# A change to a kernel

A Trainium2 kernel in raw Bass. Each change is traced through the code before it is run; then its result is given, and at the end why.

## The inputs

From the reference program:

~~~python
D_MODEL = 1024
BATCH = 1
SEQ = 1024
DEPTH = 1
CHUNK = 64
Q_BLOCK = 128
SGU_CHUNK = 128
HEAD_DIM = 64
D_ATTN = D_MODEL // 2
N_ATTN_HEADS = D_ATTN // HEAD_DIM
D_SGU = D_MODEL // 2
SGU_GROUP_DIM = 64
N_SGU_GROUPS = D_SGU // SGU_GROUP_DIM
D_MIX = D_ATTN + D_SGU
D_IN = 3 * D_ATTN + N_ATTN_HEADS + 2 * D_SGU
D_FF = -(-8 * D_MODEL // (3 * 256)) * 256
EPS = 1e-6
D_MIX_2 = D_MODEL
SC_WIDTH = D_MIX_2 // 4
SC_GROUPS = 4
SC_KERNEL = 3
GDN_WIDTH = D_MIX_2 // 2
GDN_HEADS = 4
GDN_HEAD_DIM = GDN_WIDTH // GDN_HEADS
GDN_CONV = 4
GDN_CHUNK = 64
SB_WIDTH = D_MIX_2 - SC_WIDTH - GDN_WIDTH
SB_HEADS = 4
SB_HEAD_DIM = SB_WIDTH // SB_HEADS
SB_BLOCK = 128
D_FF_2 = 256 * ((8 * D_MODEL // 3 + 255) // 256)
FFN_CONV = 3
NORM_EPS = 1e-6
SPLIT_SIZES = (SC_WIDTH, SC_WIDTH, SC_WIDTH,
               GDN_WIDTH, GDN_WIDTH, GDN_WIDTH, GDN_WIDTH, GDN_HEADS, GDN_HEADS,
               SB_WIDTH, SB_WIDTH, SB_WIDTH)
_drawn_inputs = setup_inputs
def setup_inputs(seed=0):
    out = dict(first_inputs(seed))
    for name, value in second_inputs(seed + 1).items():
        if name != "x":
            out[name + "_2"] = value
    return out
def setup_inputs(seed=0):
    import zlib
    import numpy as np
    out = dict(_drawn_inputs(seed))
    spreads = {}
    factors = {'sgu_ln_g': 3.972,
     'sgu_ln_b': 8.0,
     'w_gdn_norm_2': 8.0,
     'w_norm_ffn_2': 4.312,
     'w_norm_final_2': 2.784}
    for name, (base, spread) in spreads.items():
        noise = np.random.default_rng([zlib.crc32(name.encode()), seed]).standard_normal(out[name].shape)
        drawn = base * np.exp(spread * noise) if base else spread * noise
        out[name] = __import__('jax').numpy.asarray(drawn.astype(out[name].dtype))
    for name, factor in factors.items():
        out[name] = (out[name] * factor).astype(out[name].dtype)
    return out
~~~

## The kernel

This version passes the check below. Parts that the changes do not touch are left out, as marked.

~~~python
from contextlib import ExitStack
import concourse.bass as bass
from concourse import mybir
ALU = mybir.AluOpType
ACT = mybir.ActivationFunctionType
AX = mybir.AxisListType.X
F32 = mybir.dt.float32
F32R = mybir.dt.float32r
BF16 = mybir.dt.bfloat16
P = 128
S = 1024
D = 1024
NT = S // P
KD = D // P
HALF = 512
NB = 8
EPS = 1e-6
NEG = -1e30
# ... lines 19 to 29 left out
def setup(nc, ctx, a):
    m = Machine()
    m.nc, m.ctx, m.a = nc, ctx, a
    m.at = lambda name, shape, off, dt=F32: nc.alloc_sbuf_tensor_at(name, shape, dt, offset=BASE + int(off * KB))
# ... lines 34 to 36 left out
    m.xt_hi = m.at("xt_hi", [P, KD, S], 32, F32R)
    m.xt_lo = m.at("xt_lo", [P, KD, S], 64, F32R)
# ... lines 39 to 43 left out
    m.cols = m.at("cols", [P, 240], 205)
# ... lines 45 to 51 left out
    m.sem = lambda name: ctx.enter_context(nc.semaphore(name))
# ... lines 53 to 58 left out
ROW = {"mix_norm_g": 0, "out_norm_g": 8, "ffn_norm_g": 16, "w_norm_mix_2": 24, "w_norm_ffn_2": 32,
# ... lines 60 to 79 left out
def split_slice(m, pool, n, r, u, fresh):
    zeros = m.zero[:, 0:1].to_broadcast([P, HALF])
# ... lines 82 to 88 left out
def split_into(m, pool, n, raw, hi, lo):
    u = n % RING
    pool.wait_ge(m.loaded[u], 16 * (n // RING) + 16)
    pool.tensor_tensor(hi[:, u, :], raw[:, u, :], m.zero[:, 0:1].to_broadcast([P, HALF]), ALU.add).then_inc(m.hi_done, 1)
# ... lines 93 to 100 left out
    sem = m.dve_step if name == "dve" else m.act_step
# ... lines 102 to 111 left out
def chunk_products(m, pe, base, chunk, token_major, wait_bank=None):
    for k in range(KD):
        u = k % RING
        pe.wait_ge(m.split, base + k + 1)
        for b in range(NB):
            if k == 0 and wait_bank is not None:
                wait_bank(b)
            if token_major:
                col, tok = slice(0, HALF), slice(b * P, (b + 1) * P)
                pairs = [(m.xt_hi, m.w_hi), (m.xt_hi, m.w_lo), (m.xt_lo, m.w_hi)]
                pairs = [(x[:, k, tok], w[:, u, col]) for x, w in pairs]
            else:
                h, n = b // 4, b % 4
                col, tok = slice(n * P, (n + 1) * P), slice(h * HALF, (h + 1) * HALF)
                pairs = [(m.w_hi, m.xt_hi), (m.w_hi, m.xt_lo), (m.w_lo, m.xt_hi)]
# ... lines 127 to 138 left out
def first_stage(m, x_sb, zu, zv, v, q, k_, sp_f, csum, sums_dram, w_sT):
# ... lines 140 to 145 left out
    ss, rs = m.at("x_ss", [P, NT], 14), m.at("x_rstd", [P, NT], 14.0625)
    big_hi, big_lo = m.at("first_hi", [P, 4, HALF], 184, F32R), m.at("first_lo", [P, 4, HALF], 192, F32R)
    lng, lnb = m.at("ln_g", [P, 512], 0), m.at("ln_b", [P, 512], 2)
    wf = m.at("w_f", [P, KD, 8], 12)
# ... lines 150 to 155 stand in the diff
    sq_d, rdone, scl = (m.sem(n) for n in ("x_square_dve", "x_rstd_done", "x_scaled_done"))
    turned, t_hi, t_lo = m.sem("x_turned"), m.sem("x_hi"), m.sem("x_lo")
    evac, f_split, f_done, f_evac = m.sem("p1_evac"), m.sem("f_split"), m.sem("f_done"), m.sem("f_evac")
    summed, sums_out = m.sem("gates_summed"), m.sem("gate_sums_out")
    lnr, stat_done = m.sem("ln_rstd_done"), m.sem("ln_stat")
    cols = [1544, 1544 + 512, 1024, 0, 512]
# ... lines 162 to 168 left out
    with nc.Block() as block:
        @block.sync
        def _(sp):
# ... lines 172 to 187 left out
            sp.dma_start(lng[:, :], a["sgu_ln_g"].to_broadcast([P, 512])).then_inc(in_small, 16)
            sp.dma_start(lnb[:, :], a["sgu_ln_b"].to_broadcast([P, 512])).then_inc(in_small, 16)
# ... lines 190 to 193 left out
            for c in range(1, 5):
                load_slices(m, sp, 0, 8 * c, 8, lambda j, u: (
                    m.w_raw[:, u, :], w[bass.ds((j * RING + u) * P, P), cols[c]:cols[c] + HALF]))
                if c == 1:
                    sp.wait_ge(summed, 1)
# ... lines 199 to 204 stand in the diff
            pool.memset(m.ident[:, :], 0.0).then_inc(made, 1)
            pool.wait_ge(made, 2)
            pool.affine_select(out=m.ident[:, :], in_=m.ident[:, :], compare_op=ALU.not_equal, fill=1.0,
# ... lines 208 to 216 left out
            zeros = m.zero[:, 0:1].to_broadcast([P, HALF])
# ... lines 218 to 224 left out
            pool.tensor_tensor(wf_hi[:, :, :], wf[:, :, :], m.zero[:, 0:1].unsqueeze(2).to_broadcast([P, KD, 8]), ALU.add).then_inc(f_split, 1)
# ... lines 226 to 229 left out
        def _(pe):
# ... lines 231 to 246 left out
            for h in range(2):
                for k in range(KD):
# ... lines 249 to 253 left out
                    for b in range(4 * h, 4 * h + 4):
                        if h and k == 0:
                            pe.wait_ge(t_lo, 9 + b)
                        tok = slice(b * P, (b + 1) * P)
                        pe.matmul(m.psum[b][:, :], m.xt_hi[:, k, tok], hi, start=k == 0, stop=False)
                        pe.matmul(m.psum[b][:, :], m.xt_hi[:, k, tok], lo, start=False, stop=False)
                        mm = pe.matmul(m.psum[b][:, :], m.xt_lo[:, k, tok], hi, start=False, stop=k == KD - 1)
# ... lines 261 to 268 left out
            for h in range(2):
                tok = slice(h * HALF, (h + 1) * HALF)
                pe.wait_ge(evac, h + 1)
                for k in range(KD):
                    pe.matmul(m.psum[h][0:8, :], wf_hi[:, k, :], m.xt_hi[:, k, tok], start=k == 0, stop=False)
                    pe.matmul(m.psum[h][0:8, :], wf_hi[:, k, :], m.xt_lo[:, k, tok], start=False, stop=False)
                    mm = pe.matmul(m.psum[h][0:8, :], wf_lo[:, k, :], m.xt_hi[:, k, tok], start=False, stop=k == KD - 1)
# ... lines 276 to 291 left out
        def _(act):
# ... lines 293 to 313 left out
            def high(h, k):
                n = 8 * h + k
                act.wait_ge(turned, n + 1)
                act.activation(m.xt_hi[:, k, h * HALF:(h + 1) * HALF], m.psum[4 + n % 4][:, :], ACT.Identity,
# ... lines 318 to 357 left out
        def _(dve):
# ... lines 359 to 369 left out
            def low(h, k):
                n = 8 * h + k
                tok = slice(h * HALF, (h + 1) * HALF)
                dve.wait_ge(t_hi, n + 1)
                dve.scalar_tensor_tensor(m.xt_lo[:, k, tok], m.psum[4 + n % 4][:, :], m.cols[:, gcol + k:gcol + k + 1],
                                         m.xt_hi[:, k, tok].bitcast(F32), ALU.mult, ALU.subtract).then_inc(t_lo, 1)
# ... lines 376 to 384 left out
            for k in range(4):
                low(0, k)
            square(2)
            scale(2)
            for k in range(4, KD):
                low(0, k)
            square(3)
            scale(3)
            for k in range(KD):
                low(1, k)
# ... lines 395 to 422 left out
                    dve.tensor_scalar((q, k_)[c][:, n, h * HALF:(h + 1) * HALF], m.psum[b][:, :],
                                      (-(DH ** -0.5), 1.0)[c], None, ALU.mult).then_inc(evac, 1)
    m.slices += 40
    m.chunks += 5
def mix1_stage(m, zu, zv, v, q, k_, sums_dram, w_sT, w_out):
    lead, base = Machine(), m.slices
    cb = [m.at(f"gate_rows{i}", [P, 2, S], (20, 8)[i]) for i in range(2)]
    sc = m.at("scores", [P, 3, 2, S], 96)
    pt = [[m.at(f"probs_t_low{a}", [P, 4, HALF], 136 + 8 * a) for a in range(2)],
          [m.at(f"probs_t_high{a}", [P, 8, HALF], (48, 80)[a]) for a in range(2)]]
    attn = m.at("attn_t", [P, 2, HALF], 28)
    sq_acc, sq = m.at("attn_squares", [P, S], 0), m.at("attn_square", [P, HALF], 4)
    rb = m.at("inv_rows", [P, HALF], 16)
# ... lines 436 to 438 left out
    q_low, k_low = m.at("q_low", [P, 4, S], 168, F32R), m.at("k_low", [P, 4, S], 184, F32R)
    q_high = [None] + [m.at(f"q_high{i}", [P, S], (40, 44, 184)[i - 1], F32R) for i in (1, 2, 3)]
    k_high = [None] + [m.at(f"k_high{i}", [P, S], (72, 76, 188)[i - 1], F32R) for i in (1, 2, 3)]
# ... lines 442 to 444 left out
    go = ROW["out_norm_g"]
    units = [(hp, i) for hp in range(4) for i in (7, 6, 5, 4, 3, 2, 1, 0)]
# ... lines 447 to 466 left out
        return sum(1 for x in groups[:n + 1] if (x[2] == 0) == (which == "act"))
    in_cb, sgu, sgu_out = [m.sem(f"gate_rows_in{i}") for i in range(2)], m.sem("sgu"), m.sem("sgu_out")
    qk, scored, expd, turned = m.sem("qk"), m.sem("scored"), m.sem("probs"), m.sem("probs_turned")
# ... lines 470 to 481 stand in the diff
                  .then_inc(in_cb[hp % 2], 16)
            if hp == 2:
                sp.wait_ge(scored, at_piece[(15, 1, 1)] + 1)
# ... lines 485 to 489 left out
    def tensor(pe):
        def scores(u):
            hp, i = units[u]
            for c in banks_of(u):
# ... lines 494 to 497 left out
                tok = slice(i * P, (i + 1) * P)
                if hp:
                    pe.wait_ge(qk_parts, 4 * hp)
                    terms = [(q_high[hp][:, tok], k_high[hp][:, c0:c1]), (q_high[hp][:, tok], k_low[:, hp, c0:c1]),
                             (q_low[:, hp, tok], k_high[hp][:, c0:c1])]
                else:
                    terms = [(q[:, hp, tok], k_[:, hp, c0:c1])]
# ... lines 505 to 517 left out
        def turn(u, a):
            hp, i = units[u]
# ... lines 520 to 531 left out
        def values(hh, part):
            hp, high = hh // 2, 1 - hh % 2
# ... lines 534 to 545 left out
            for j in range(parts[part], parts[part + 1]):
                c0 = max(0, j - 4 * high) * P
                for a in range(2):
                    mm = pe.matmul(m.psum[6][64 * a:64 * a + 64, c0:HALF],
                                   v[:, j, (2 * hp + a) * DH:(2 * hp + a + 1) * DH], pt[high][a][:, j, c0:HALF],
# ... lines 551 to 553 left out
        def spread_rows(hh):
# ... lines 555 to 557 left out
            for w in range(4 * hh, 4 * hh + 4):
                iq = units[w][1] % 4
                for a in range(2):
                    mm = pe.matmul(m.psum[7][64 * a:64 * a + 64, iq * P:(iq + 1) * P],
                                   rl[:, 2 * w + a:2 * w + a + 1].to_broadcast([P, 64]), m.ident[:, :],
# ... lines 563 to 601 left out
            sgu_turn(n)
        for part in range(len(VALUE_SLOTS)):
            values(NU // 4 - 1, part)
        spread_rows(NU // 4 - 1)
# ... lines 606 to 612 stand in the diff
        elif bank == 4:
            pe.wait_ge(pta, copied(NG - 1, "act"))
        elif bank == 6:
            pe.wait_ge(attn_out, 8)
# ... lines 617 to 625 left out
    def vector(dve):
        def sgu_gate(g):
            dve.wait_ge(sgu, g + 1)
            dve.scalar_tensor_tensor(zu[:, :, g * 64:(g + 1) * 64],
                                     m.psum[6 + g % 2][:, :].rearrange("p (c d) -> p c d", c=NT),
                                     m.cols[:, ROW["b_s"] + g:ROW["b_s"] + g + 1],
                                     zu[:, :, g * 64:(g + 1) * 64], ALU.add, ALU.mult).then_inc(sgu_out, 1)
# ... lines 633 to 639 stand in the diff
            for c in banks_of(u):
                c0, c1 = width(u, c)
                for a in range(2):
                    n = at_piece[(u, a, c)]
                    dve.wait_ge(qk, n + 1)
                    final = c1 == (i + 1) * P
                    low = -10 * NEG
                    if c0:
                        dve.wait_ge(scored, n - 1)
                        low = m0[:, 2 * u + a:2 * u + a + 1]
                    to = mx if final else m0
                    dve.tensor_tensor_reduce(sc[:, u % 3, a, c0:c1], m.psum[2 * a + c][:, 0:c1 - c0],
                                             cb[hp % 2][:, a, c0:c1], 1.0, low, ALU.add, ALU.min,
                                             to[:, 2 * u + a:2 * u + a + 1]).then_inc(scored, 1)
        def copies(u, a):
            hp, i = units[u]
            if i >= 4:
                n = at_group[(u, a, 1)]
                dve.wait_ge(turned, n + 1)
                if hp:
                    dve.wait_ge(pv, 2 * hp - 1)
# ... lines 661 to 665 left out
        def out(hh):
            if hh >= 2:
                dve.wait_ge(a_lo, hh - 1)
                dve.wait_ge(a_hi, hh - 1)
                dve.wait_ge(a_sq, min(hh - 1, 8))
# ... lines 671 to 676 stand in the diff
            dve.wait_ge(s_hi, n + 1)
            dve.scalar_tensor_tensor(m.xt_lo[:, 4 + k, tok], m.psum[n % 4][:, :], m.cols[:, go + 4 + k:go + 5 + k],
                                     m.xt_hi[:, 4 + k, tok].bitcast(F32), ALU.mult, ALU.subtract).then_inc(s_lo, 1)
# ... lines 680 to 685 left out
        for u in range(NU):
# ... lines 687 to 699 left out
            if u == LAST + 3:
                inverse(NU // 4 - 1)
            if u % 4 == 3 and u > 4:
# ... lines 703 to 709 stand in the diff
        def exps(u, a):
            n = (units[u][1] + 1) * P
            act.wait_ge(scored, at_piece[(u, a, banks_of(u)[-1])] + 1)
# ... lines 713 to 715 left out
        def copies(u, a):
            hp, i = units[u]
# ... lines 718 to 720 left out
            if hp:
                act.wait_ge(pv, 2 * hp - high)
# ... lines 723 to 731 left out
        def high(hh):
            hp, half = hh // 2, 1 - hh % 2
            act.wait_ge(attn_out, hh + 1)
            act.activation(m.xt_hi[:, hp, half * HALF:(half + 1) * HALF], attn[:, hh % 2, :], ACT.Identity,
                           scale=m.cols[:, go + hp:go + hp + 1]).then_inc(a_hi, 1)
        def sgu_high(n):
# ... lines 738 to 741 left out
            act.activation(m.xt_hi[:, 4 + k, h * HALF:(h + 1) * HALF], m.psum[n % 4][:, :], ACT.Identity,
                           scale=m.cols[:, go + 4 + k:go + 5 + k]).then_inc(s_hi, 1)
# ... lines 744 to 775 left out
    def gpsimd(pool):
        def parts_of(hp):
            if hp == 3:
                pool.wait_ge(scored, at_piece[(15, 1, 1)] + 1)
            pool.tensor_tensor(q_high[hp][:, :], q[:, hp, :], m.zero[:, 0:1].to_broadcast([P, S]), ALU.add).then_inc(qk_parts, 1)
            pool.tensor_tensor(k_high[hp][:, :], k_[:, hp, :], m.zero[:, 0:1].to_broadcast([P, S]), ALU.add).then_inc(qk_parts, 1)
            pool.wait_ge(qk_parts, 4 * hp - 3)
            pool.tensor_tensor(q_low[:, hp, :], q[:, hp, :], q_high[hp][:, :].bitcast(F32), ALU.subtract).then_inc(qk_parts, 1)
            pool.wait_ge(qk_parts, 4 * hp - 2)
            pool.tensor_tensor(k_low[:, hp, :], k_[:, hp, :], k_high[hp][:, :].bitcast(F32), ALU.subtract).then_inc(qk_parts, 1)
        parts_of(1)
        for hh in range(8):
            hp, half = hh // 2, 1 - hh % 2
            tok = slice(half * HALF, (half + 1) * HALF)
            if hh in (1, 3):
                parts_of((hh + 3) // 2)
# ... lines 792 to 805 stand in the diff
            else:
                pool.tensor_tensor(sq_acc[:, tok], attn[:, hh % 2, :], attn[:, hh % 2, :], ALU.mult).then_inc(a_sq, 1)
            if hh == 4:
                pool.wait_ge(scored, at_piece[(23, 1, 1)] + 1)
# ... lines 810 to 824 left out
        self.sem, self.base = sem, 0
# ... lines 826 to 838 left out
UP = len(STEPS)
# ... lines 840 to 854 left out
RING_UP, RING_DOWN = (0, 4, 16, 20, 8, 12), (24, 28, 184, 188, 192, 196)
# ... lines 856 to 859 left out
def ring_table():
    place, before, last = [], [], {}
# ... lines 862 to 865 left out
    low = [RING_UP[(UP + j) % 6] for j in range(6)]
    for j in range(2 * len(UNITS)):
        at = (low[:4] + list(RING_X) + low[4:])[j % 14] if j < 42 else (low + list(RING_DOWN))[(j - 42) % 12]
# ... lines 869 to 882 left out
def mlp_stage(m, tag, w_out, lead, load_x, gcol, w_up, w_down, x_sb, conv, gain, store, next_gcol=None, nxt=None):
# ... lines 884 to 888 left out
    KQ = KD // 2
    PAD = 2
    T = (slice(0, HALF), slice(HALF, S))
    (evac, in_x, in_x2, filled, sq, logd, rdone, scl, turned, x_f, x_hi, x_lo, x_lop, x_dif, x_out,
# ... lines 893 to 902 left out
    xt_lo_f = m.at("xt_lo_whole" + tag, [P, KD, S], 64)
# ... lines 904 to 907 left out
    raw = m.at("hidden_raw" + tag, [P, 4, PAD + S], 183.75)
    mix = m.at("hidden" + tag, [P, 4, S], 136)
# ... lines 910 to 917 left out
    x_mid = nc.dram_tensor("x_mid" + tag, [S, D], F32, kind="Internal").ap()
# ... lines 919 to 931 left out
    def number(part, c, kk):
        return 2 * kk + c if lead is None else 8 * part + 4 * c + kk
    def feature(part, kk):
        return kk if lead is None else (4 + kk, kk)[part]
# ... lines 936 to 982 left out
        before = sum(16 * (1 + len(D_OP[UNITS[v][1]][:2])) for v in range(i, u + 1, LOADS))
# ... lines 984 to 1030 left out
    def x_op(x, k):
# ... lines 1032 to 1037 left out
        kk, tok = {2: (k, T[0]), 4: (KQ + k, T[0]), 3: (k, T[1]), 5: (KQ + k, T[1])}[x]
        return m.xt_hi[:, kk, tok], m.xt_lo[:, kk, tok]
# ... lines 1040 to 1045 left out
    with nc.Block() as block:
        @block.sync
        def _(sp):
# ... lines 1049 to 1112 left out
            for u in range(LOADS, N):
# ... lines 1114 to 1120 left out
                if u == 2 * FI + 3:
                    sp.dma_start(g[:, :], gain.rearrange("(a n) -> a n", a=1).to_broadcast([P, D])).then_inc(in_g.sem, 16)
# ... lines 1123 to 1144 left out
        def _(pool):
            zeros = m.zero[:, 0:1].to_broadcast([P, HALF])
# ... lines 1147 to 1155 left out
            def low(e):
                ge(pool, whi, e + 1)
                pool.tensor_tensor(shaped(ring_lo[SLOT[e]][:, :], e), source(e), shaped(ring_hi[SLOT[e]][:, :].bitcast(F32), e),
                                   ALU.subtract).then_inc(wlo.sem, 1)
# ... lines 1160 to 1356 left out
        def square_rstd(act, which, t, src, junk):
            act.activation(junk, src, ACT.Square, accum_out=ss[:, which, t:t + 1]).then_inc(sq.sem, 1)
# ... lines 1359 to 1366 left out
        def _(act):
# ... lines 1368 to 1412 left out
            def silu(q, r):
# ... lines 1414 to 1423 left out
                act.activation(mix[:, r, :], raw[:, r, PAD:PAD + S], ACT.Silu).then_inc(sig.sem, 1)
# ... lines 1425 to 1565 left out
        def _(dve):
# ... lines 1567 to 1649 left out
            def second_half(k):
# ... lines 1651 to 1659 left out
                dve.scalar_tensor_tensor(m.xt_lo[:, KQ + k, T[1]], b22_k[:, :], gain_b22,
                                         m.xt_hi[:, KQ + k, T[1]].bitcast(F32), ALU.mult, ALU.subtract).then_inc(x_lo.sem, 1)
# ... lines 1662 to 1742 left out
            def low(u):
                for e in range(UP + 2 * u, UP + 2 * u + (2 if both_low(UNITS[u][2]) else 1)):
                    ge(dve, whi, e + 1)
                    dve.tensor_tensor(ring_lo[SLOT[e]][:, :], source(e), ring_hi[SLOT[e]][:, :].bitcast(F32),
                                      ALU.subtract).then_inc(lod.sem, 1)
# ... lines 1748 to 1769 left out
            def low_next(n):
                h, k = n // KD, n % KD
                ge(dve, t_hi, n + 1)
                dve.scalar_tensor_tensor(m.xt_lo[:, k, T[h]], m.psum[n % 4][:, :], m.cols[:, next_gcol + k:next_gcol + k + 1],
                                         m.xt_hi[:, k, T[h]].bitcast(F32), ALU.mult, ALU.subtract).then_inc(t_lo.sem, 1)
# ... lines 1775 to 1863 left out
def proj2_stage(m, sc, qkv, gz, sqk, sv, gates):
# ... lines 1865 to 1873 left out
    bias_in, rows, turned = m.sem("gate_bias_in"), m.sem("gate_rows"), m.sem("gate_cols")
# ... lines 1875 to 1929 left out
    def gpsimd(pool):
# ... lines 1931 to 1939 left out
        pool.tensor_tensor(wf_hi[:, :, :], wf[:, :, :], m.zero[:, 0:1].unsqueeze(2).to_broadcast([P, KD, 8]),
# ... lines 1941 to 1971 left out
    def tensor(pe, turn, t_lo, dn_ev):
        base, c0 = nxt.base, nxt.c0
        def gates_of(h):
            tok = slice(h * HALF, (h + 1) * HALF)
# ... lines 1976 to 1978 left out
            for k in range(KD):
                pe.matmul(m.psum[4 + h][0:8, :], wf_hi[:, k, :], m.xt_hi[:, k, tok], start=k == 0, stop=False)
                pe.matmul(m.psum[4 + h][0:8, :], wf_hi[:, k, :], m.xt_lo[:, k, tok], start=False, stop=False)
                mm = pe.matmul(m.psum[4 + h][0:8, :], wf_lo[:, k, :], m.xt_hi[:, k, tok], start=False, stop=k == KD - 1)
            mm.then_inc(f_done, 1)
        for h in range(2):
            tok = slice(h * HALF, (h + 1) * HALF)
            for k in range(KD):
# ... lines 1987 to 1991 left out
                for n in range(4):
                    bank, col = m.psum[4 + n - 4 * h], slice(n * P, (n + 1) * P)
# ... lines 1994 to 1997 left out
                    pe.matmul(bank[:, :], hi[:, col], m.xt_hi[:, k, tok], start=k == 0, stop=False)
                    pe.matmul(bank[:, :], hi[:, col], m.xt_lo[:, k, tok], start=False, stop=False)
                    mm = pe.matmul(bank[:, :], lo[:, col], m.xt_hi[:, k, tok], start=False, stop=k == KD - 1)
# ... lines 2001 to 2032 left out
        for c in range(1, NC):
            def wait_bank(b):
# ... lines 2035 to 2044 left out
                if c == NC - 1 and b == 1:
                    pe.wait_ge(evac, 8 * c)
                    pe.wait_ge(rows, 4)
                    for i in range(2):
                        for x in range(2):
                            mm = pe.matmul(m.psum[4 + 2 * i + x][:, :], m.sel[:, 4 * i, :], thirds[:, x * HALF:(x + 1) * HALF],
                                           start=True, stop=True)
                            if i:
                                mm = pe.matmul(m.psum[4 + 2 * i + x][:, :], m.ident_b[:, :],
                                               m.later_b[:, :].unsqueeze(1).to_broadcast([P, 4, P]),
# ... lines 2055 to 2063 left out
            for h in range(2):
                tok = slice(h * HALF, (h + 1) * HALF)
                for k in range(KD):
# ... lines 2067 to 2070 left out
                    for n in range(4):
                        b, col = 4 * h + n, slice(n * P, (n + 1) * P)
                        if k == 0:
                            wait_bank(b)
                        pe.matmul(m.psum[b][:, :], m.w_hi[:, u, col], m.xt_hi[:, k, tok], start=k == 0, stop=False)
                        pe.matmul(m.psum[b][:, :], m.w_hi[:, u, col], m.xt_lo[:, k, tok], start=False, stop=False)
                        mm = pe.matmul(m.psum[b][:, :], m.w_lo[:, u, col], m.xt_hi[:, k, tok], start=False, stop=k == KD - 1)
# ... lines 2078 to 2172 left out
    def vector(dve):
# ... lines 2174 to 2177 left out
        for to in (4, 5):
# ... lines 2179 to 2203 left out
        step(dve.tensor_copy(m.sel[:, 0:4, :], heads[:, 0:4].unsqueeze(2).to_broadcast([96, 4, P])))
        dve.tensor_copy(m.sel[:, 4:8, :], heads[:, 8:12].unsqueeze(2).to_broadcast([96, 4, P])).then_inc(rows, 1)
# ... lines 2206 to 2215 left out
        for x, job in enumerate(order):
            dve.wait_ge(last_tap, x + 1)
            taps = 2 if job[0] == "s" else 3
            for n in range(1, taps + 1):
                y = conv[:, x % 2, n:S]
                ins = dve.scalar_tensor_tensor(y, source(job)[:, 0:S - n], tap(job, n), y, ALU.mult, ALU.add)
# ... lines 2222 to 2235 left out
        for x in range(2):
            four = slice(4 * x, 4 * x + 4)
            step(dve.tensor_tensor(diag[:, :, :], Kb[:, four, :], m.ident[:, :].unsqueeze(1).to_broadcast([P, 4, P]), ALU.mult))
# ... lines 2239 to 2245 left out
        up, low = slice(0, P // 2), slice(P // 2, P)
        for x in range(2):
            four = slice(4 * x, 4 * x + 4)
            kk = m.psum[6 + x][:, :].rearrange("p (c n) -> p c n", n=P)
            for part in (up, low):
                dve.tensor_tensor(gates["LT"][part, four, :], kk[part, :, part], GBb[part, four, part], ALU.mult)
            dve.tensor_tensor(gates["LQ"][up, four, :], kk[up, :, low], GBb[up, four, low], ALU.mult).then_inc(head, 1)
# ... lines 2253 to 2268 left out
def delta_stage(m, q_, k_, v_, gates, t_at, sv, svt):
    nc, a = m.nc, m.a
    at = m.at
    B = P // 2
    a_t, kd, elast = t_at["a_t"], t_at["kd"], t_at["elast"]
    X, XT, T1 = (at(n, [P, NT, B], k) for n, k in (("X", 64), ("XT", 66), ("T1", 72)))
    LT, LQ = gates["LT"], gates["LQ"]
# ... lines 2276 to 2282 left out
    eps128 = at("eps128", [P, 1], 118)
    made = gates["made"]
    pe_s, dve_s, act_s, pool_s = m.sem("delta_pe"), m.sem("delta_dve"), m.sem("delta_act"), m.sem("delta_pool")
# ... lines 2286 to 2298 stand in the diff
    DVE_FIRST = ["XT", "vb", "rq", "ea"]
    BANK = {"ssq": 2, "kt": 0, "vt": 4, "xi": 6, "kq": 6}
    PE_END = [("w0", 0), ("w1", 0), ("xi", 1), ("u0", 0), ("u1", 0), ("kq", 1)]
    ACT_END = [("w0", 0), ("w1", 0), ("xi", 1), ("u0", 0), ("u1", 0)]
    DVE_END = [("XT", 1), ("LQ", 1)]
    def pe_order():
        events = [(0, n) for n in PE_FIRST]
        for h in range(HG):
            for j in LEV:
                kinds = ("x", "xt") if j < 6 else ("xt",)
                events += [(h + 1, n) for n, _ in PE_SLOTS.get((j, -1), ()) if h + 1 < HG]
                events += [(h, f"t{j}0"), (h, f"t{j}1")]
                events += [(h + 1, n) for n, _ in PE_SLOTS.get((j, 0), ()) if h + 1 < HG]
                events += [(h, f"{n}{j}0") for n in kinds]
                events += [(h + 1, n) for n, _ in PE_SLOTS.get((j, 1), ()) if h + 1 < HG]
# ... lines 2314 to 2318 left out
    DVE_EV = program_order(DVE_FIRST, DVE_SLOTS,
# ... lines 2320 to 2334 left out
    def blocks(bank, rows=slice(0, P), n=HALF):
        return bank[rows, 0:n].rearrange("p (c n) -> p c n", n=B)
    UPPER, LOWER = slice(0, B), slice(B, P)
    DIAGONAL = ((UPPER, slice(0, B)), (LOWER, slice(B, P)))
    def half(t, g):
        return t[:, 4 * g:4 * g + 4, :]
    def at_bank(h, n):
        return BANK[n] if h == 0 else 2 if n == "kk" else 6
    def flat(t, c):
        return t[:, :, :].rearrange("p c n -> p (c n)")[:, c * HALF:(c + 1) * HALF]
    with nc.Block() as block:
        @block.gpsimd
        def _(pool):
            pool.memset(ones[:, :], 1.0).then_inc(made, 1)
            pool.memset(eps128[:, :], EPS * P).then_inc(made, 1)
            for h in range(HG):
                dve_at(pool, h, "LT")
                if h:
                    pe_at(pool, h, "kk")
                pool.tensor_tensor(XT[:, :, :], LT[:, :, :],
                                   levels[:, 0, :].unsqueeze(1).to_broadcast([P, NT, B]), ALU.mult).then_inc(pool_s, 1)
                for j in LEV[:-1]:
# ... lines 2357 to 2360 left out
                    pool.tensor_tensor(LM[j % 2][:, :, :], LT[:, :, :],
                                       levels[:, j, :].unsqueeze(1).to_broadcast([P, NT, B]), ALU.mult).then_inc(pool_s, 1)
                    if j == 2:
                        act_at(pool, h, "ktcopy")
# ... lines 2365 to 2367 left out
                        pool.tensor_tensor(ke[:, :, :], kd[:, h, :, :],
                                           small[:, 8, :].unsqueeze(2).to_broadcast([P, NT, P]), ALU.mult).then_inc(pool_s, 1)
                    elif j == 3:
                        pool_at(pool, h, "ke")
                        pool.tensor_tensor(kd[:, h, :, :], kd[:, h, :, :],
                                           small[:, 9, :].unsqueeze(2).to_broadcast([P, NT, P]), ALU.mult).then_inc(pool_s, 1)
        @block.scalar
        def _(act):
# ... lines 2376 to 2382 left out
            def prepare(h, n):
# ... lines 2384 to 2387 left out
                elif n == "gcopy":
                    if h:
                        dve_at(act, h - 1, "qe")
                    pair(lambda c: flat(Gb, c), "g", h, ACT.Copy)
                elif n == "gbcopy":
                    pair(lambda c: flat(GBb, c), "gb", h, ACT.Copy)
                elif n == "lnq":
                    pair(lambda c: flat(Qb, c), "ssq", h, ACT.Ln, scale=float(P), bias=eps128[:, 0:1])
                elif n == "lnk":
                    pair(lambda c: flat(Kb, c), "ssk", h, ACT.Ln, bias=m.eps[:, 0:1])
                elif n == "ktcopy":
                    pair(lambda c: kd[:, h, 4 * c:4 * c + 4, :].rearrange("p c n -> p (c n)"), "kt", h, ACT.Copy)
                elif n == "er1":
                    dve_at(act, h, "rq")
# ... lines 2402 to 2410 left out
                else:
                    t = Qm if n[:2] == "ea" else GBb
                    dve_at(act, h, "ea" if t is Qm else "rk")
# ... lines 2414 to 2419 left out
            for h in range(HG):
                for j, g in SLOT_KEYS:
                    if g == 0:
                        for half_ in (0, 1):
                            pe_at(act, h, f"t{j}{half_}")
                            rows = slice(0, P) if j < 6 else LOWER
# ... lines 2426 to 2440 left out
        def _(dve):
            step = in_turn(m, dve, "dve")
            step(dve.memset(whole[LOWER, :, 0:B], 0.0))
            eyes = eye[:, :].unsqueeze(1).to_broadcast([P, NT, B])
            def prepare(h, n):
                if n == "gsum":
# ... lines 2447 to 2449 left out
                elif n == "rq":
                    act_at(dve, h, "lnq")
                    dve.scalar_tensor_tensor(Qb[:, :, :], Qb[:, :, :], -0.5, Gb[:, :, :], ALU.mult, ALU.add).then_inc(dve_s, 1)
                elif n == "lns":
                    act_at(dve, h, "lnk")
                    if h:
                        dve_at(dve, h - 1, "a_t")
                    step(dve.tensor_tensor(Qm[:, :, :], Kb[:, :, :], m.ident[:, :].unsqueeze(1).to_broadcast([P, NT, P]), ALU.mult))
                    dve.tensor_reduce(small[:, 1, :], Qm[:, :, :], AX, ALU.add).then_inc(dve_s, 1)
                elif n == "b":
                    dve_at(dve, h, "lns")
                    dve_at(dve, h, "gsum")
# ... lines 2462 to 2465 left out
                elif n == "rk":
                    act_at(dve, h, "lnk")
# ... lines 2468 to 2470 left out
                elif n == "vb":
                    pe_at(dve, h, "vt")
                    for c in range(2):
                        ins = dve.tensor_tensor(v_[:, h, c * HALF:(c + 1) * HALF].rearrange("p (c n) -> p c n", n=P),
                                                tiles(m.psum[at_bank(h, "vt") + c]),
                                                beta[:, 4 * c:4 * c + 4, h].unsqueeze(2).to_broadcast([P, 4, P]), ALU.mult)
                    ins.then_inc(dve_s, 1)
                elif n == "ea":
                    dve_at(dve, h, "rq")
                    dve_at(dve, h, "lns")
                    dve.tensor_tensor(Qm[:, :, :], Qb[:, :, :], mask[:, :].unsqueeze(1).to_broadcast([P, NT, P]),
                                      ALU.add).then_inc(dve_s, 1)
                elif n == "a_t":
                    pe_at(dve, h, "kq")
                    act_at(dve, h, "ea")
                    for c in range(2):
                        ins = dve.tensor_tensor(a_t[:, h, 4 * c:4 * c + 4, :], tiles(m.psum[6 + c]), half(Qm, c), ALU.mult)
# ... lines 2488 to 2492 left out
            def start(h, n):
                if n == "LT":
                    pe_at(dve, h, "kk")
# ... lines 2496 to 2498 left out
                    for c in range(2):
                        for rows, cols in DIAGONAL:
                            ins = dve.tensor_tensor(LT[rows, 4 * c:4 * c + 4, :], tiles(m.psum[2 + c])[rows, :, cols],
# ... lines 2502 to 2506 left out
                else:
                    pe_at(dve, h, "kk")
# ... lines 2509 to 2513 left out
            for n in DVE_FIRST:
                if n in ("LT", "XT", "LQ"):
# ... lines 2516 to 2518 left out
            for h in range(HG):
                dve_at(dve, h, "XT")
                for j, g in SLOT_KEYS:
                    four = slice(4 * g, 4 * g + 4)
                    if j < 6:
                        rows = slice(0, P) if j < 5 else UPPER
# ... lines 2525 to 2539 left out
                    for n, ahead in DVE_SLOTS.get((j, g), ()):
                        if h + ahead < HG:
                            if n == "LT":
# ... lines 2543 to 2545 left out
                    if h == HG - 1 and g and 2 <= j < 6:
                        n = j - 2
                        dve_at(dve, h, "qe")
# ... lines 2549 to 2556 left out
        def _(pe):
# ... lines 2558 to 2561 left out
            def by_chunk(bank, product):
                for c in range(NT):
                    mm = product(m.psum[bank + c // 4][:, (c % 4) * P:(c % 4 + 1) * P], slice(c * P, (c + 1) * P))
# ... lines 2565 to 2571 left out
            ALL = slice(0, B)
# ... lines 2573 to 2577 left out
            def prepare(h, n):
                bank = at_bank(h, n)
                if n == "g":
                    dve_at(pe, h - 1, "a_t")
                    broadcast(bank, m.sel[:, h, :], lambda c: gates["thirds"][:, c * HALF:(c + 1) * HALF])
                elif n == "gb":
                    act_at(pe, h, "gcopy")
                    for c in range(2):
                        pe.matmul(m.psum[bank + c][:, :], m.sel[:, 4 + h, :], gates["thirds"][:, c * HALF:(c + 1) * HALF],
                                  start=True, stop=True)
                        mm = pe.matmul(m.psum[bank + c][:, :], m.ident_b[:, :],
                                       m.later_b[:, :].unsqueeze(1).to_broadcast([P, 4, P]),
                                       start=False, stop=True, skip_group_check=True)
                    mm.then_inc(pe_s, 1)
                elif n == "ssq":
                    if h:
                        act_at(pe, h, "lnk")
# ... lines 2595 to 2597 left out
                elif n == "ssk":
# ... lines 2599 to 2601 left out
                elif n == "kt":
                    if h:
                        act_at(pe, h, "lnq")
# ... lines 2605 to 2611 left out
                elif n == "vt":
                    if h:
                        act_at(pe, h, "ktcopy")
                    by_chunk(bank, lambda out, tok: pe.transpose(out, v_[:, h, tok], m.ident[:, :]))
                elif n == "kk":
# ... lines 2617 to 2622 left out
            def values_turn(n):
                if n < 2:
                    dve_at(pe, HG - 1, "a_t")
# ... lines 2626 to 2633 left out
            for h in range(HG):
                act_at(pe, h, "xi")
                for j in LEV:
                    for n, _ in PE_SLOTS.get((j, -1), ()):
# ... lines 2638 to 2641 left out
                    for g in (0, 1):
# ... lines 2643 to 2646 left out
                        else:
                            act_at(pe, h, "ktcopy")
# ... lines 2649 to 2682 left out
def read_stage(m, q_, k_, v_, t_at, gz, sc, sqk, svt, first):
    nc = m.nc
    a_t, kd, elast = t_at["a_t"], t_at["kd"], t_at["elast"]
# ... lines 2686 to 2691 left out
    zc, sp, acc, A = (m.at(n, [P, 4, HALF], 120 + 8 * i) for i, n in enumerate(("z_capped", "softplus", "later", "weights")))
# ... lines 2693 to 2714 left out
    with nc.Block() as block:
# ... lines 2716 to 2719 left out
        def _(pool):
# ... lines 2721 to 2728 left out
            pool.tensor_tensor(all_r[:, :], allm[:, :], m.zero[:, 0:1].to_broadcast([P, P]), ALU.add).then_inc(made, 1)
            split_first(m, pool, m.slices)
            for c in range(NT):
                pool.wait_ge(rs_done, 2 * c + 2)
                g4 = gz[:, c, :].rearrange("p (h n) -> p h n", h=HG)
                pool.tensor_tensor(g4, g4, rs[:, c, :].unsqueeze(2).to_broadcast([P, HG, P]), ALU.mult).then_inc(gated, 1)
# ... lines 2735 to 2749 left out
        def _(pe):
            for c in range(NT):
# ... lines 2752 to 2758 left out
                for h in range(HG):
# ... lines 2760 to 2763 left out
                    pe.matmul(m.psum[4 + h][:, 0:P], a_t[:, h, c, :], vn[:, h, :], start=False, stop=True).then_inc(pe_s, 1)
# ... lines 2765 to 2838 left out
        def _(dve):
# ... lines 2840 to 2891 left out
            def gate_low(i):
# ... lines 2893 to 2895 left out
                dve.scalar_tensor_tensor(m.xt_lo[:, 2 + k, tok], m.psum[turn_bank(i)][:, :], m.cols[:, gn:gn + 1],
                                         m.xt_hi[:, 2 + k, tok].bitcast(F32), ALU.mult, ALU.subtract).then_inc(g_lo, 1)
# ... lines 2898 to 2918 left out
        def _(act):
# ... lines 2920 to 2932 left out
            for k in range(2):
                act.activation(m.xt_hi[:, k, :], sc[:, k, :], ACT.Copy).then_inc(sc_hi, 1)
# ... lines 2935 to 2952 left out
            def output_high(p):
                g, b, q = steps[p]
                if b == 0:
                    act.wait_ge(added, 2 * p + 2)
                    act.activation(m.xt_hi[:, 6 + q, g * HALF:(g + 1) * HALF], m.psum[6 + q][:, :], ACT.Copy).then_inc(y_hi, 1)
# ... lines 2958 to 2988 left out
def program(m, out):
# ... lines 2990 to 2996 left out
    sums_dram = m.nc.dram_tensor("gate_sums", [8, S], F32, kind="Internal").ap()
# ... lines 2998 to 3045 left out
~~~

## The check

Each version is built for the chip and then run in the instruction-level simulator with its race detector on. The run must end, and the outputs must be finite and agree with the reference within bounds. A version can fail by a data race, a semaphore race, a deadlock, NaN or inf, wrong values, a read of memory that it has not written, or a refusal by the build. The simulator fills memory that was never written with NaN and refuses most reads of bytes that still belong to an earlier tile.

## Change 1, to the kernel above

~~~diff
--- before.py
+++ after.py
@@ -150,6 +150,7 @@
     wf_hi, wf_lo = m.at("w_f_hi", [P, KD, 8], 12.25, F32R), m.at("w_f_lo", [P, KD, 8], 12.5, F32R)
     bf = m.at("b_f_col", [8, 1], 12.75)
     stats, mv, ln_r = m.at("ln_stats", [P, NT, 6], 13), m.at("ln_mv", [P, NT, 2], 13.25), m.at("ln_rstd", [P, NT], 13.5)
+    m.first_rows, m.first_rows_in = m.at("gate_rows_first", [P, 2, S], 20), m.sem("gate_rows_first_in")
     in_x = [m.sem(f"in_x{j}") for j in range(4)]
     in_rows, in_ws, in_small = m.sem("in_rows"), m.sem("in_ws"), m.sem("in_small")
     made, masked, vec_turned, cols_done = m.sem("made"), m.sem("masked"), m.sem("vec_turned"), m.sem("cols_done")
@@ -199,6 +200,8 @@
                     sp.dma_start(sums_dram, csum[:, :]).then_inc(sums_out, 16)
             sp.wait_ge(in_small, 64)
             sp.wait_ge(sums_out, 16)
+            for a_ in range(2):
+                sp.dma_start(m.first_rows[:, a_, :], sums_dram[a_:a_ + 1, :].to_broadcast([P, S])).then_inc(m.first_rows_in, 16)
         @block.gpsimd
         def _(pool):
             pool.memset(rows[:, :, :], 0.0).then_inc(made, 1)
@@ -470,12 +473,12 @@
     pta, ptd, pv, inv = m.sem("probs_t_act"), m.sem("probs_t_dve"), m.sem("pv"), m.sem("inv_done")
     rows, rows_in, attn_out = m.sem("inv_spread"), m.sem("inv_rows_in"), m.sem("attn_out")
     a_hi, a_lo, a_sq, sq_one = m.sem("attn_hi"), m.sem("attn_lo"), m.sem("attn_sq"), m.sem("attn_sq_one")
-    a_prod = m.sem("attn_times_gain")
+    a_prod, a_lo_end = m.sem("attn_times_gain"), m.sem("attn_lo_end")
     s_turn, s_hi, s_lo = m.sem("sgu_turned"), m.sem("sgu_hi"), m.sem("sgu_lo")
     s_ss, ss_done, r_done, start = m.sem("sgu_ss"), m.sem("attn_ss"), m.sem("mix_rstd_done"), m.sem("mix_start")
     def sync(sp):
         for hp in range(4):
-            for a in range(2):
+            for a in range(2 if hp else 0):
                 if hp >= 2:
                     sp.wait_ge(scored, at_piece[(8 * (hp - 2) + 7, 1, 1)] + 1)
                 sp.dma_start(cb[hp % 2][:, a, :], sums_dram[2 * hp + a:2 * hp + a + 1, :].to_broadcast([P, S]))\
@@ -606,7 +609,8 @@
     def ready(pe, part, bank):
         if part:
             pe.wait_ge(a_hi, 8)
-            pe.wait_ge(a_lo, 8)
+            pe.wait_ge(a_lo, 6)
+            pe.wait_ge(a_lo_end, 2)
         elif bank < 4:
             pe.wait_ge(s_lo, 5 + bank)
             pe.wait_ge(s_hi, 8)
@@ -633,7 +637,10 @@
         def score(u):
             hp, i = units[u]
             if u % 8 == 0:
-                dve.wait_ge(in_cb[hp % 2], 32 * (hp // 2) + 32)
+                if hp:
+                    dve.wait_ge(in_cb[hp % 2], 32 * ((hp - 1) // 2) + 32)
+                else:
+                    dve.wait_ge(m.first_rows_in, 32)
             if u >= 3:
                 last = at_group[(u - 3, 1, units[u - 3][1] // 4)]
                 dve.wait_ge(turned, last + 1)
@@ -671,6 +678,11 @@
             dve.wait_ge(pv, hh + 1)
             dve.wait_ge(rows_in, hh + 1)
             dve.tensor_tensor(attn[:, hh % 2, :], m.psum[6][:, :], rb[:, :], ALU.mult).then_inc(attn_out, 1)
+        def low(hh):
+            tok = slice((1 - hh % 2) * HALF, (2 - hh % 2) * HALF)
+            dve.wait_ge(a_hi, hh + 1)
+            dve.scalar_tensor_tensor(m.xt_lo[:, 3, tok], attn[:, hh % 2, :], m.cols[:, go + 3:go + 4],
+                                     m.xt_hi[:, 3, tok].bitcast(F32), ALU.mult, ALU.subtract).then_inc(a_lo_end, 1)
         def sgu_low(n):
             h, k = n // 4, n % 4
             tok = slice(h * HALF, (h + 1) * HALF)
@@ -703,7 +715,9 @@
                 out(u // 4 - 1)
         for n in range(4, 8):
             sgu_low(n)
+        low(6)
         out(NU // 4 - 1)
+        low(7)
         dve.wait_ge(ss_done, 1)
         dve.tensor_copy(ss[:, 0, :], m.psum[7][:, 0:NT]).then_inc(ss_done, 1)
     def scalar(act):
@@ -792,14 +806,15 @@
             pool.wait_ge(attn_out, hh + 1)
             if hh:
                 pool.wait_ge(a_sq, hh)
-            pool.tensor_tensor(sq[:, :], attn[:, hh % 2, :], m.cols[:, go + hp:go + hp + 1].to_broadcast([P, HALF]),
-                               ALU.mult).then_inc(a_prod, 1)
-            pool.wait_ge(a_prod, hh + 1)
-            pool.wait_ge(a_hi, hh + 1)
-            pool.tensor_tensor(m.xt_lo[:, hp, tok], sq[:, :], m.xt_hi[:, hp, tok].bitcast(F32),
-                               ALU.subtract).then_inc(a_lo, 1)
+            if hh < 6:
+                pool.tensor_tensor(sq[:, :], attn[:, hh % 2, :], m.cols[:, go + hp:go + hp + 1].to_broadcast([P, HALF]),
+                                   ALU.mult).then_inc(a_prod, 1)
+                pool.wait_ge(a_prod, hh + 1)
+                pool.wait_ge(a_hi, hh + 1)
+                pool.tensor_tensor(m.xt_lo[:, hp, tok], sq[:, :], m.xt_hi[:, hp, tok].bitcast(F32),
+                                   ALU.subtract).then_inc(a_lo, 1)
             if hp:
-                pool.wait_ge(a_lo, hh + 1)
+                pool.wait_ge(a_lo, min(hh + 1, 6))
                 pool.tensor_tensor(sq[:, :], attn[:, hh % 2, :], attn[:, hh % 2, :], ALU.mult).then_inc(sq_one, 1)
                 pool.wait_ge(sq_one, hh - 1)
                 pool.tensor_tensor(sq_acc[:, tok], sq_acc[:, tok], sq[:, :], ALU.add).then_inc(a_sq, 1)
@@ -2286,13 +2301,13 @@
     sv_turned, sv_in = m.sem("sv_turned"), m.sem("sv_in")
     LEV = LEVELS
     DONE = {(0, n) for n in ("ssk", "kk", "lnk", "elt0", "elt", "gsum", "rk", "lns", "b", "LT", "LQ")}
-    PE_SLOTS = {(2, 0): [("g", 1)], (3, -1): [("gb", 1)], (3, 1): [("ssk", 1)], (4, 0): [("ssq", 1)],
-                (4, 1): [("kt", 1)], (6, -1): [("vt", 1)], (6, 0): [("kk", 1)]}
+    PE_SLOTS = {(2, 0): [("g", 1)], (2, 1): [("gb", 1)], (3, 0): [("ssk", 1)], (3, 1): [("ssq", 1)],
+                (4, 0): [("kt", 1)], (6, -1): [("vt", 1)], (6, 0): [("kk", 1)]}
     ACT_SLOTS = {(1, 0): [("sqk", 1)], (1, 1): [("sqq", 1)], (2, 0): [("gcopy", 1)], (2, 1): [("gbcopy", 1)],
-                 (3, 1): [("lnk", 1)], (4, 0): [("lnq", 1)], (4, 1): [("ktcopy", 1), ("elt0", 1)],
+                 (3, 0): [("lnk", 1)], (3, 1): [("lnq", 1)], (4, 0): [("ktcopy", 1)], (4, 1): [("elt0", 1)],
                  (5, 0): [("elt", 1)], (5, 1): [("ex", 1), ("er1", 1)], (6, 0): [("ea0", 1)], (6, 1): [("ea", 1)]}
-    DVE_SLOTS = {(1, 1): [("a_t", 0), ("qe", 0)], (2, 1): [("gsum", 1)], (3, 1): [("lns", 1), ("b", 1), ("rk", 1)],
-                 (4, 1): [("rq", 1)], (5, 0): [("ea", 1)], (5, 1): [("LT", 1)], (6, 1): [("vb", 1)]}
+    DVE_SLOTS = {(1, 1): [("a_t", 0), ("qe", 0)], (2, 1): [("gsum", 1)], (3, 0): [("lns", 1)], (3, 1): [("b", 1), ("rk", 1)],
+                 (4, 0): [("rq", 1)], (5, 0): [("ea", 1)], (5, 1): [("LT", 1)], (6, 1): [("vb", 1)]}
     PE_FIRST = ["kt", "vt", "ssq", "xi", "kq"]
     ACT_FIRST = ["ktcopy", "lnq", "xi", "ex", "er1"]
     ACT_LEVEL = {(0, 1): [(0, "ea0"), (0, "ea")]}
~~~

### Trace

1. The diff in order.
   - first_stage: new tensor `gate_rows_first` [P,2,S] F32 at 20 KB, and semaphore `gate_rows_first_in`.
   - first_stage sync: after `sums_out`, two broadcast DMAs from `sums_dram` rows 0 and 1.
   - mix1: new semaphore `a_lo_end`.
   - mix1 sync: no `cb` loads for hp=0.
   - `ready`: `a_lo` 8 becomes `a_lo` 6 plus `a_lo_end` 2.
   - `score`: the waits on `in_cb` are renumbered, and hp=0 waits on `first_rows_in` 32.
   - vector: new `low(hh)`, called for 6 and 7.
   - gpsimd: product and subtraction only for hh<6, and the a_lo wait is capped at 6.
   - delta_stage: PE, ACT and DVE slots move earlier.

2. First rows: size and source. [P,2,1024] F32 is 8 KiB per partition, so bytes 20 to 28 KB. `cb[0]` is `m.at("gate_rows0", [P, 2, S], 20)`, the same base, shape and dtype, so element (p,a,s) has one address under both names. The source rows are `sums_dram[a_:a_+1]` with a_=0,1, which equal 2*hp+a for hp=0. `sp.wait_ge(sums_out, 16)` precedes both, so the DRAM rows have landed; the Trainium skill's DMA page asks for exactly the full completion count there.

3. Is the read of `gate_rows0` at hp=0 a read of unwritten bytes? `score(u)` still reads `cb[hp % 2][:, a, c0:c1]`, while the writer used `m.first_rows`. The bytes are identical. These are fixed-offset SBUF tensors, not pool tiles with a release, and the code overlays others the same way (`xt_lo_whole` at 64 over `m.xt_lo`). By address the bytes are written. Whether the simulator ties ownership to the name of a fixed-offset tensor cannot be settled from the printed lines; this stays a residual risk.

4. What else lives at 20 to 28 KB in first_stage? Printed neighbours are ln_g 0 to 2, ln_b 2 to 4, w_f and small ones 12 to 14.1, and first_hi and first_lo from 184. None meets 20 to 28. Places of csum, sp_f and the x buffers are left out. If csum were there, the wait on `sums_out` covers its DMA read. The DMAs also come after all the ring loads for c=1..4, so late in the block. No overlap is shown.

5. Counting the rows. `first_rows_in` gets 2×16=32 and DVE waits 32, the full sum, so neither DMA can be mistaken for the other. `in_cb[1]`: hp=1 gives 32, wait 32*0+32=32; hp=3 gives 64, wait 32*1+32=64. `in_cb[0]`: now only hp=2 adds, 32, and the wait is 32*(1//2)+32=32. The hp=2 overwrite waits on `scored` for (7,1,1)+1, so the last hp=0 reader is done. These counts agree.

6. Attention low halves. Pool now increments a_lo for hh=0..5, 6 in all. `out(hh)` waits a_lo hh-1: out(7) waits 6, out(6) waits 5, both reachable. `ready` waits 6 and 2. Pool's own wait is min(hh+1,6). Any further a_lo user in left-out lines cannot be checked.

7. Does Pool's `sq` still have its hazards covered for hh=6 and 7? At hh=6 it waits a_sq 6, so the addition that read `sq` for hh=5 is done, and a_lo 6, so the last subtraction is done. It writes `sq` with sq_one reaching 5, and `pool.wait_ge(sq_one, hh - 1)` is 5. At hh=7: a_sq 7, sq_one 6, wait 6. The removed a_hi wait guarded only the xt_hi read that was removed with it.

8. `low(6)`: attn[0], xt_hi[:,3], gain go+3. Old index was hp=6//2=3 and go+hp, the same. tok: 1-0=1, so 512:1024; for hh=7, 0:512. Same slices as before. Wait a_hi 7 means ACT `high(6)` is complete; ACT waits attn_out 7, issued at the loop's out(6). low(6) stands before out(7), but high(6) needs only attn_out 7, so no printed edge makes ACT wait on out(7) first. low(7) waits a_hi 8, which follows attn_out 8, so DVE's own write of attn[1] is also visible; the Trainium skill warns that same-engine program order alone would not suffice.

9. Does `xt_lo[:,3]` overlap a live buffer? It is 64+12=76 to 80 KB, where `k_high2` sits. Its PE readers are the hp=2 scores, u=16..23. DVE has waited `qk` for all of those pieces long before u=31, so the write is ordered behind them. pt high for a=1 begins at 80. Operands are all SBUF F32 or F32R, like the other low halves. The consumers in `ready` wait a_lo_end 2.

10. Delta slots for head h+1. Banks by `at_bank`: all but kk use 6 and 7. The chain is as follows.
   - PE (2,0) g waits a_t of h, DVE (1,1).
   - ACT (2,0) gcopy waits g and qe.
   - PE (2,1) gb waits gcopy; ACT (2,1) gbcopy.
   - PE (3,0) ssk; ACT (3,0) lnk.
   - PE (3,1) ssq waits lnk; ACT (3,1) lnq.
   - PE (4,0) kt waits lnq; ACT (4,0) ktcopy.
   - PE (6,-1) vt waits ktcopy.
   Each wait points to an event in an earlier or the same slot, with the producer ahead in its own queue. `pe_order` reads keys (j,-1), (j,0) and (j,1), so every new key is listed, and no event is lost: g, gb, ssk, ssq, kt, vt, kk remain seven. ssk's own waits are left out.

11. Does DVE block in a cycle? (3,0) lns waits lnk at ACT (3,0), which needs ssk, emitted by PE before its x30 products. PE does not need lns for ssk. (3,1) b waits lns and gsum of (2,1); rk waits lnk. (4,0) rq waits lnq of ACT (3,1). ACT er1 at (5,1) waits rq at (4,0); elt0 at (4,1) follows rk at (3,1). No cycle appears.

12. Do earlier writes clobber? gcopy, gbcopy and gsum keep their ACT and DVE slots. lns writes Qm, and still waits `a_t` of h-1. lnk writes Kb after ssk has read the squares; lnq likewise with ssq. ktcopy writes kd[:,h+1], while Pool touches kd[:,h] at that point; Pool of the next head waits ktcopy through `act_at(pool, h, "ktcopy")`. Ordered.

13. Weighing: counts, buffers and the delta chain agree. The riskiest access is the hp=0 read at 20 KB through `cb[0]`; it is closed by equal addresses and `dve.wait_ge(m.first_rows_in, 32)`, with the name of the tensor and unseen tenants of 20 to 28 KB left as doubts. The forecast is a pass.

Verdict before the run: it passes the check (chance of passing: 72 in 100).

### Result

The version read memory that it had not written, or went out of bounds.

~~~text
RuntimeError: Attempt to read data for sbuf tensor gate_rows0_2045 (id: 46) accessed memory that's potentially conflicting with
  - gate_rows_first_88 (line 33, 
~~~

## Trying a fix

Step 3's residual risk is the fault: `gate_rows0_2045` (id 46) is `cb[0]`, read by `score`; `gate_rows_first_88` is `m.first_rows`, placed through line 33's `m.at`. The message is cut there. Making `cb[0]` that tensor gives every use one name.

~~~diff
--- before.py
+++ after.py
@@ -430,5 +430,5 @@
 def mix1_stage(m, zu, zv, v, q, k_, sums_dram, w_sT, w_out):
     lead, base = Machine(), m.slices
-    cb = [m.at(f"gate_rows{i}", [P, 2, S], (20, 8)[i]) for i in range(2)]
+    cb = [m.first_rows, m.at("gate_rows1", [P, 2, S], 8)]
     sc = m.at("scores", [P, 3, 2, S], 96)
     pt = [[m.at(f"probs_t_low{a}", [P, 4, HALF], 136 + 8 * a) for a in range(2)],
~~~

Both early DMAs, the hp=0 reads, the hp=2 refill and its reads now use one tensor at the same address, shape and dtype, so the gate rows have no second name on these bytes. Counts and space stay the same. An unseen tenant of 20 to 28 KB in the cut list, or a later fault in the attention tail or delta slots, could still show. A pass is more likely than not. Chance of passing: 79 in 100.

The patched version passed the check.

The run confirms that the hp=0 reads pass once they go through `m.first_rows`; the patched version was not run on a chip. Addresses, waits and transfers are as before, so the program does the same work as before the patch, and only the ownership check is quieted. The patch gives up no part of the change. Choosing `m.first_rows` for hp=0 inside `score` would be another place, untested.

## Why change 1 failed

The check's own rule decides: most reads of bytes that still belong to an earlier tile are refused, and it covers fixed-offset tensors at one address. Before the change the sync queue filled `cb[0]` through `cb[hp % 2]`, the name that `score` reads. By the printed code a chip would read the intended rows: the addresses are equal, and the wait for 32 is the full count of two DMAs.

The trace in hindsight. Step 3 went wrong in its weighing. It asked the right question, then rested on "By address the bytes are written" and left the name as "a residual risk". The stated check refuses most reads of bytes that still belong to an earlier tile, and two `m.at` calls make two tensors. Its support, `xt_lo_whole` over `m.xt_lo`, shows an overlay's allocation only; no printed line reads that overlay before writing it under its own name. Step 13 repeated the error by saying that the read "is closed by equal addresses".

Step 8 holds: DVE's own write of `attn[1]` is visible to `low(7)` through `a_hi` 8, since `high` waits for `attn_out`. The counts of steps 5 and 6, such as `in_cb` 32 and 64 and `a_lo` 6 with `a_lo_end` 2, stand in the patched version, which passed.

To carry over. When a load is moved to an earlier stage under a new fixed-offset tensor, check that the later reader uses that same tensor object: this checker refuses most reads through a second tensor over the same bytes when they were last written under the first, whatever the semaphores say.
